# A change to a kernel

A Trainium2 kernel in Tile for eight cores. Each change is traced through the code before it is run; then its result is given, and at the end why.

## The inputs

From the reference program:

~~~python
D_MODEL = 2048
BATCH = 1
SEQ = 256
DEPTH = 1
HEAD_DIM = 128
A_HEADS = D_MODEL // (2 * HEAD_DIM)
A_WIDTH = A_HEADS * HEAD_DIM
DILATED_PAIRS = ((128, 1), (512, 4), (2048, 16))
BLK = 128
ROPE_THETA = 500000.0
A_ROT_DIM = HEAD_DIM // 4
B_HEADS = D_MODEL // (2 * HEAD_DIM)
MLA_Q_RANK = D_MODEL // 4
MLA_KV_RANK = D_MODEL // 4
MLA_NOPE = 128
MLA_ROPE = 64
MLA_V = 128
B_WIDTH = B_HEADS * MLA_V
MIX_WIDTH = A_WIDTH + B_WIDTH
IN_SPLITS = [A_WIDTH, 2 * A_WIDTH, 3 * A_WIDTH, 3 * A_WIDTH + MLA_Q_RANK,
             3 * A_WIDTH + MLA_Q_RANK + MLA_KV_RANK]
IN_COLS = 3 * A_WIDTH + MLA_Q_RANK + MLA_KV_RANK + MLA_ROPE
PEER_HEADS = 8
PEER_N_KEYS = 128
PEER_N_EXPERTS = PEER_N_KEYS ** 2
PEER_TOPK = 16
PEER_KEY_DIM = 256
PEER_CHUNK = 128
DN_ALPHA = (2 * DEPTH) ** 0.25
DN_BETA = (8 * DEPTH) ** -0.25
kernel_name = 'hybrid_dilated_mla_peer_block'
_first_inputs = setup_float32
_narrow_inputs = setup_float32
~~~

The reference program's inputs, by name, type and shape, before any split over the cores:

~~~text
x: bfloat16 [1, 256, 2048]
c: bfloat16 [1, 2048]
w_ada: bfloat16 [1, 2048, 12288]
b_ada: bfloat16 [1, 12288]
w_in: bfloat16 [1, 2048, 4160]
g_q_lat: bfloat16 [1, 512]
g_kv_lat: bfloat16 [1, 512]
w_uq: bfloat16 [1, 512, 1536]
w_uk: bfloat16 [1, 512, 1024]
w_uv: bfloat16 [1, 512, 1024]
g_out_a: bfloat16 [1, 1024]
g_out_b: bfloat16 [1, 1024]
w_o: bfloat16 [1, 2048, 2048]
ln1_g: bfloat16 [1, 2048]
ln1_b: bfloat16 [1, 2048]
w_pq: bfloat16 [1, 2048, 2048]
sub_key_1: bfloat16 [1, 128, 128]
sub_key_2: bfloat16 [1, 128, 128]
u_table: bfloat16 [1, 16384, 2048]
v_table: bfloat16 [1, 16384, 2048]
ln2_g: bfloat16 [1, 2048]
ln2_b: bfloat16 [1, 2048]
~~~

## The kernel

This version passes the check below. Parts that the changes do not touch are left out, as marked.

~~~python
import math
import ml_dtypes
import numpy as np
import concourse.bass as bass
from concourse import mybir
BF = mybir.dt.bfloat16
F32 = mybir.dt.float32
U32 = mybir.dt.uint32
ALU = mybir.AluOpType
ACTF = mybir.ActivationFunctionType
AX = mybir.AxisListType
G8 = [list(range(8))]
ALPHA = 2.0 ** 0.25
NEG = -1.0e30
SHARD8 = ("core_a", "core_b", "hbm")
def input_shard_spec():
    return {
        "u_table": (None, SHARD8, None),
        "v_table": (None, SHARD8, None),
        "w_pq": (None, None, SHARD8),
        "w_uq": (None, None, SHARD8),
        "w_uk": (None, None, SHARD8),
# ... lines 23 to 29 left out
def _constants():
# ... lines 31 to 35 left out
    rope[:32, 0] = np.cos(np.tile(inv_a, 2)[:, None] * t)
    rope[:32, 1] = np.sin(np.tile(inv_a, 2)[:, None] * t)
    rope[:, 2] = np.cos(np.tile(inv_b, 2)[:, None] * t)
    rope[:, 3] = np.sin(np.tile(inv_b, 2)[:, None] * t)
# ... lines 40 to 56 left out
    for i in range(32):
        pb[32 + i, i] = -1
        pb[i, 32 + i] = 1
    iota2 = np.broadcast_to(np.repeat(np.arange(128), 2)[None], (128, 256))
    mats = np.concatenate([eye, np.ones((128, 128)), pa, pb, iota2], 1).astype(bf)
    ioa = np.zeros((8, 128, 32), bf)
    for e in range(8):
        ioa[e] = np.repeat(np.arange(16) + 16 * e, 2)[None]
    io16 = np.broadcast_to(np.arange(16, dtype=np.float32)[None], (128, 16)).copy()
    return rope, masks, cmask, mats, ioa, io16
def kernel(tc, ins, outs):
    nc = tc.nc
    V, S, P, T = nc.vector, nc.scalar, nc.gpsimd, nc.tensor
# ... lines 70 to 76 left out
    pid = nc.sync.partition_id()
    dma = nc.sync.dma_start
    dma2 = nc.scalar.dma_start
    x = ins["x"][0]
    w_ada = ins["w_ada"][0]
    w_in = ins["w_in"][0]
    def dep(a, b, sync=True):
        tc.add_manual_dep(a.ins, b.ins.name, mybir.DependencyInfo(mybir.DependencyClass.Sync if sync else mybir.DependencyClass.NoSync, mybir.DependencyReason.DATA))
    chain = []
    bulk_depth = [3]
    def bulk(out, in_, depth=None):
        depth = depth or bulk_depth[0]
        ld = dma(out=out, in_=in_)
        if len(chain) >= depth:
            dep(ld, chain[-depth])
        chain.append(ld)
        return ld
    def gather(out_ap, in_ap, pattern):
        with tc.collective(replica_groups=G8, shared_outs=[out_ap], sems=1) as cc:
            inc = cc.remote_dma_broadcast_einops(out_ap, in_ap, remote_sem=cc.sems[0], repeat=pattern)
            cc.wait_inc(cc.sems[0], inc, acquire=[out_ap])
    def alltoall(out_ap, in_ap, pattern):
        with tc.collective(replica_groups=G8, shared_outs=[out_ap], sems=1) as cc:
            inc = cc.remote_dma_broadcast_einops(out_ap, in_ap, remote_sem=cc.sems[0], rearrange=pattern)
            cc.wait_inc(cc.sems[0], inc, acquire=[out_ap])
    from contextlib import ExitStack
    with ExitStack() as es:
        per = es.enter_context(tc.tile_pool(name="per", bufs=1))
        psp = es.enter_context(tc.psum_pool(name="ps", bufs=8))
        sm = es.enter_context(tc.tile_pool(name="sm", bufs=2))
        def bank(dt=F32):
            return psp.tile([128, 512 if dt == F32 else 1024], dt, tag="b", name="bk")
        def ptile(shape, dt, name):
            return per.tile(shape, dt, name=name)
        e1_cm = tc.tile_pool(name="e1", bufs=1)
        e1 = e1_cm.__enter__()
        ad_cm = tc.tile_pool(name="ad", bufs=1)
        ad = ad_cm.__enter__()
        e2_cm = tc.tile_pool(name="e2", bufs=1, side="right")
        ea = e2_cm.__enter__()
# ... lines 117 to 120 left out
        V.memset(eps6[:], 1e-6)
        def rsq(dst, src, eps, scale=1.0):
            S.activation(dst, src, ACTF.Ln, bias=eps[:], scale=scale)
            S.activation(dst, dst, ACTF.Exp, scale=-0.5)
        xt = [e1.tile([128, 2048], BF, name="xt%d" % i) for i in range(2)]
        cvec = ptile([16, 128], BF, "cvec")
# ... lines 127 to 132 left out
        for i in range(2):
            dma(out=xt[i][:], in_=x[i * 128:(i + 1) * 128])
        ada = {}
        def load_ada(m):
            w = ad.tile([128, 16, 256], BF, name="ada%d" % m, tag="ada%d" % {1: 0, 0: 1, 2: 2, 4: 0, 3: 1}[m])
            ada[m] = w
            for j in range(2):
                f = bulk if m > 1 else dma
                f(out=w[:, j * 8:(j + 1) * 8], in_=w_ada[j * 1024:(j + 1) * 1024, bass.ds(pid * 256 + m * 2048, 256)].rearrange("(k p) f -> p k f", p=128))
        load_ada(1)
# ... lines 143 to 150 left out
        bvec = ptile([6, 256], BF, "bvec")
        dma(out=bvec[:], in_=ins["b_ada"][0].rearrange("(m f) -> m f", m=6)[:, bass.ds(pid * 256, 256)])
        rope_t = ea.tile([64, 4, 256], F32, name="rope_t")
        masks = ea.tile([128, 2, 256], F32, name="masks")
        cmask = ea.tile([128, 2, 256], BF, name="cmask")
        def load_win(name, off, n, dyn=True):
            w = e1.tile([128, 16, n], BF, name=name)
            src = w_in[:, bass.ds(pid * n + off, n)] if dyn else w_in[:, off:off + n]
            for j in range(2):
                bulk(w[:, j * 8:(j + 1) * 8], src[j * 1024:(j + 1) * 1024].rearrange("(k p) f -> p k f", p=128))
            return w
        w_c = load_win("w_c", 3072, 128)
        w_uq = ea.tile([128, 4, 192], BF, name="w_uq")
        w_uk = ea.tile([128, 4, 128], BF, name="w_uk")
        w_uv = ea.tile([128, 4, 128], BF, name="w_uv")
# ... lines 166 to 175 left out
        xo = ea.tile([128, 2, 256], BF, name="xo")
        bulk(xo[:], x[:, bass.ds(pid * 256, 256)].rearrange("(i p) f -> p i f", p=128))
        def transpose(out_ap, in_ap):
            n = in_ap.shape[0]
            T.transpose(out_ap, in_ap, ident[0:n, 0:n])
# ... lines 181 to 184 left out
        th = ptile([128, 16], F32, "th")
        S.activation(th[:], cT[:], ACTF.Exp, scale=-1.0)
        V.tensor_scalar(th[:], th[:], 1.0, None, ALU.add)
        V.reciprocal(th[:], th[:])
# ... lines 189 to 192 left out
        def mod_cols(pm, col, m):
            for h in range(2):
                for k in range(16):
                    T.matmul(pm[:, 2 * (col + h):2 * (col + h) + 2], lhsT=ada[m][:, k, h * 128:(h + 1) * 128], rhs=cact[:, k], start=(k == 0), stop=(k == 15))
# ... lines 197 to 209 left out
        xnT = e1.tile([128, 16, 256], BF, name="xnT")
        hT = e1.tile([128, 16, 256], BF, name="hT")
        for i in range(2):
            st = sm.tile([128, 4, 6], F32, name="st")
            for j in range(4):
                V.bn_stats(st[:, j], xt[i][:, j * 512:(j + 1) * 512])
            mv = sm.tile([128, 2], F32, name="mv")
# ... lines 217 to 219 left out
            for g in range(2):
                pb = bank(BF)
                for k in range(8):
                    transpose(pb[:, k * 128:(k + 1) * 128], xt[i][:, (g * 8 + k) * 128:(g * 8 + k + 1) * 128])
                (V.tensor_copy if g else S.copy)(xnT[:, g * 8:g * 8 + 8, i * 128:(i + 1) * 128], pb[:].rearrange("p (k t) -> p k t", k=8))
        M1 = ptile([128, 8, 4], F32, "M1")
        gather(M1[:], mod1[:], "R p f -> S p R f")
        for k in range(16):
            sc, sh = M1[:, k // 2, 2 + k % 2:3 + k % 2], M1[:, k // 2, k % 2:1 + k % 2]
            if k % 3 == 2:
                S.activation(hT[:, k], xnT[:, k], ACTF.Identity, bias=sh, scale=sc)
            else:
                V.tensor_scalar(hT[:, k], xnT[:, k], sc, sh, ALU.mult, ALU.add)
        es.enter_context(tc.manual_schedule(engines={mybir.EngineType.PE, mybir.EngineType.DVE, mybir.EngineType.Activation}))
        def proj(out_ap, w, n=128):
            for k in range(16):
                T.matmul(out_ap, lhsT=w[:, k, 0:n], rhs=hT[:, k], start=(k == 0), stop=(k == 15))
        pc = bank()
        proj(pc[:, 0:256], w_c)
        cown = ea.tile([128, 256], F32, name="cown")
        V.tensor_copy(cown[:], pc[:, 0:256])
        call = ea.tile([128, 8, 256], F32, name="call")
        gather(call[:], cown[:], "R p f -> S p R f")
        bulk_depth[0] = 2
        load_ada(2)
        w_o = ea.tile([128, 16, 256], BF, name="w_o")
        for j in range(2):
            bulk(w_o[:, j * 8:(j + 1) * 8], ins["w_o"][0][j * 1024:(j + 1) * 1024].rearrange("(k p) f -> p k f", p=128))
        load_ada(4)
        load_ada(3)
        vT = ptile([128, 28], F32, "vT")
        pb = bank(BF)
        transpose(pb[:, 0:28], vec[:])
        V.tensor_copy(vT[:], pb[:, 0:28])
        w_uq32 = ea.tile([128, 4, 192], F32, name="w_uq32")
        w_uk32 = ea.tile([128, 4, 128], F32, name="w_uk32")
        for k in range(4):
            V.tensor_scalar(w_uk32[:, k], w_uk[:, k], vT[:, 8 + k:9 + k], None, ALU.mult)
        for k in range(4):
            V.tensor_scalar(w_uq32[:, k], w_uq[:, k], vT[:, 4 + k:5 + k], None, ALU.mult)
        lg_, lb_ = vT[:, 0:2], vT[:, 2:4]
        ident32 = ptile([128, 128], F32, "ident32")
        V.tensor_copy(ident32[:], ident)
# ... lines 263 to 266 left out
        IN = 1.0 / 2048
# ... lines 268 to 282 left out
        perm_b32 = ea.tile([64, 64], F32, name="perm_b32")
        V.tensor_copy(perm_b32[:], perm_b[0:64])
        def rope_fix(dst, raw, n, perm, cos, sin):
            w = raw.shape[-1]
            sw = bank()
            T.matmul(sw[0:n, 0:w], lhsT=perm[0:n, 0:n], rhs=raw[0:n], start=True, stop=True)
            t1 = ea.tile([n, w], F32, name="rp1", tag="rp1_%d" % w)
            t2 = ea.tile([n, w], F32, name="rp2", tag="rp2_%d" % w)
            r = w // 256
            cs = cos.unsqueeze(1).broadcast_to([n, r, 256])
            sn = sin.unsqueeze(1).broadcast_to([n, r, 256])
            V.tensor_tensor(t1[:].rearrange("p (r t) -> p r t", r=r), raw[0:n].rearrange("p (r t) -> p r t", r=r), cs, ALU.mult)
            V.tensor_tensor(t2[:].rearrange("p (r t) -> p r t", r=r), sw[0:n, 0:w].rearrange("p (r t) -> p r t", r=r), sn, ALU.mult)
            V.tensor_tensor(dst[0:n], t1[:], t2[:], ALU.add)
        qk = ea.tile([128, 512], BF, name="qk")
        pqk = bank()
        proj(pqk[:, 0:256], w_q)
        proj(pqk[:, 256:512], w_k)
        S.copy(qk[:], pqk[:])
        kn = ea.tile([128, 256], F32, name="kn")
        va = ea.tile([128, 2, 128], BF, name="va")
        qn = ea.tile([128, 256], F32, name="qn")
        qr = ea.tile([64, 256], F32, name="qr")
        kr = ea.tile([64, 256], F32, name="kr")
        rcol = ea.tile([128, 4], F32, name="rcol")
        vb = ea.tile([128, 2, 128], BF, name="vb")
        def score_b(ps, i, nk):
            T.matmul(ps, lhsT=qn[:, i * 128:(i + 1) * 128], rhs=kn[:, 0:nk], start=True, stop=False)
            T.matmul(ps, lhsT=qr[:, i * 128:(i + 1) * 128], rhs=kr[:, 0:nk], start=False, stop=True)
        def score_a(ps, i, nk):
            T.matmul(ps, lhsT=qk[:, i * 128:(i + 1) * 128], rhs=qk[:, 256:256 + nk], start=True, stop=True)
        BR = {"a": (score_a, masks, 128.0 ** -0.5, None, va), "b": (score_b, cmask, 192.0 ** -0.5, rcol, vb)}
        oT = [ea.tile([128, 2, 128], BF, name="oT%d" % i) for i in range(2)]
        G = [ea.tile([128, 8, 2, 128], BF, name="G%d" % i) for i in range(2)]
        ps_, lg_t, pe_t, mx_t, pt_t = {}, {}, {}, {}, {}
        def at_score(br, i):
            ps_[br, i] = bank()
            nk = (i + 1) * 128
            BR[br][0](ps_[br, i][:, 0:nk], i, nk)
        def at_max(br, i):
            _, mask, scale, rq, _ = BR[br]
            nk = (i + 1) * 128
            ps = ps_[br, i]
            lg = lg_t[br, i] = ea.tile([128, 256], F32, name="lg", tag="lg", bufs=4)
            if rq is None:
                V.tensor_tensor(lg[:, 0:nk], ps[:, 0:nk], mask[:, i, 0:nk], ALU.add)
            else:
                V.scalar_tensor_tensor(lg[:, 0:nk], ps[:, 0:nk], rq[:, i:i + 1], mask[:, i, 0:nk], ALU.mult, ALU.add)
            mx = mx_t[br, i] = ea.tile([128, 1], F32, name="mx", tag="mx", bufs=4)
            V.tensor_reduce(mx[:], lg[:, 0:nk], axis=AX.X, op=ALU.max)
            V.tensor_scalar(mx[:], mx[:], -scale, None, ALU.mult)
        def at_exp(br, i):
            scale = BR[br][2]
            nk = (i + 1) * 128
            pe = pe_t[br, i] = ea.tile([128, 256], BF, name="pe", tag="pe", bufs=4)
            l = ea.tile([128, 1], F32, name="l", tag="l", bufs=4)
            S.activation(pe[:, 0:nk], lg_t[br, i][:, 0:nk], ACTF.Exp, bias=mx_t[br, i][:], scale=scale, accum_out=l[:])
            V.reciprocal(l[:], l[:])
            V.tensor_scalar(pe[:, 0:nk], pe[:, 0:nk], l[:], None, ALU.mult)
        def at_tr(br, i):
            nk = (i + 1) * 128
            pb = bank(BF)
            for j in range(i + 1):
                transpose(pb[:, j * 128:(j + 1) * 128], pe_t[br, i][:, j * 128:(j + 1) * 128])
            pt = pt_t[br, i] = ea.tile([128, 2, 128], BF, name="pt", tag="pt", bufs=4)
            (V.tensor_copy if br == "b" else S.copy)(pt[:, 0:i + 1], pb[:, 0:nk].rearrange("p (j q) -> p j q", q=128))
        def at_out(br, i):
            vv = BR[br][4]
            po = bank()
            for j in range(i + 1):
                T.matmul(po[:, 0:128], lhsT=vv[:, j], rhs=pt_t[br, i][:, j], start=(j == 0), stop=(j == i))
            return (S.copy if br == "b" else V.tensor_copy)(oT[i][:, 1 if br == "b" else 0], po[:, 0:128])
        rope_fix(qk[:], qk[:], 32, perm_a, rope_t[0:32, 0], rope_t[0:32, 1])
        pn = bank()
        for k in range(4):
            T.matmul(pn[:, 256:512], lhsT=w_uk32[:, k], rhs=call[:, 4 + k], start=(k == 0), stop=(k == 3))
        csq = ea.tile([128, 8, 256], BF, name="csq")
        S.activation(csq[:, 4:8], call[:, 4:8], ACTF.Square)
        P.tensor_tensor(csq[:, 0:4], call[:, 0:4], call[:, 0:4], ALU.mult)
        ckb = ea.tile([128, 4, 256], BF, name="ckb")
# ... lines 363 to 368 left out
        at_max("a", 1)
        pss = bank()
        for k in range(4):
            T.matmul(pss[:, 0:256], lhsT=ones, rhs=csq[:, 4 + k], start=(k == 0), stop=(k == 3))
        rkb = ea.tile([128, 256], F32, name="rkb")
        rsq(rkb[:], pss[:, 0:256], eps6, 1.0 / 512)
        pqr = bank()
        for k in range(4):
            T.matmul(pqr[0:64, 0:256], lhsT=w_uq32[:, k, 128:192], rhs=call[:, k], start=(k == 0), stop=(k == 3))
        qr_raw = ea.tile([64, 256], F32, name="qr_raw")
        S.copy(qr_raw[:], pqr[0:64, 0:256])
        S.copy(qn[:], pn[:, 0:256])
        at_exp("a", 0)
        V.tensor_tensor(kn[:], pn[:, 256:512], rkb[:], ALU.mult)
        pr = bank()
        proj(pr[0:64, 0:256], w_kr, 64)
        kr_raw = ea.tile([64, 256], F32, name="kr_raw")
        S.copy(kr_raw[:], pr[0:64, 0:256])
        pst = bank()
        for w in range(2):
# ... lines 389 to 397 left out
        for i in range(2):
            for k in range(16):
                T.matmul(pv[:, i * 128:(i + 1) * 128], lhsT=hT[:, k, i * 128:(i + 1) * 128], rhs=w_v[:, k], start=(k == 0), stop=(k == 15))
        S.copy(va[:], pv[:, 0:256].rearrange("p (i e) -> p i e", i=2))
        at_tr("a", 0)
        at_exp("a", 1)
# ... lines 404 to 418 left out
        at_out("b", 0)
        gather(G[0][:].rearrange("p r b t -> p r (b t)"), oT[0][:].rearrange("p b t -> p (b t)"), "R p f -> S p R f")
        at_out("a", 1)
        at_tr("b", 1)
        at_out("b", 1)
        gather(G[1][:].rearrange("p r b t -> p r (b t)"), oT[1][:].rearrange("p b t -> p (b t)"), "R p f -> S p R f")
        mod2 = ptile([128, 3, 2], F32, "mod2")
        def mod_mm(ms):
            pm = bank()
            for n, m in enumerate(ms):
                mod_cols(pm, 2 * n, m)
            return pm
        def mod_ev(pm, n0, ms):
            w = 2 * len(ms)
            V.tensor_reduce(mod2[:, n0:n0 + len(ms)].rearrange("p m h -> p (m h)"), pm[:, 0:2 * w].rearrange("p (c a) -> p c a", a=2), axis=AX.X, op=ALU.add)
            for n, m in enumerate(ms):
                V.tensor_tensor(mod2[:, n0 + n], mod2[:, n0 + n], bada[:, m], ALU.add)
# ... lines 436 to 438 left out
        def own_vectors():
            V.tensor_tensor(gsv[:], lg_, s2v, ALU.mult)
            V.tensor_scalar(ccol[:, :, 0], gsv[:], -1.0, None, ALU.mult)
            V.tensor_tensor(ccol[:, :, 1], lb_, s2v, ALU.mult)
            V.tensor_copy(ccol[:, :, 2], s2v)
            V.tensor_copy(ccol[:, :, 3], e2v)
        xoT = ea.tile([128, 2, 256], F32, name="xoT")
        pb = bank(BF)
        for kk in range(2):
# ... lines 448 to 450 left out
        for k in range(16):
            if k % 3 == 2:
                S.activation(w_o[:, k], w_o[:, k], ACTF.Copy, scale=vT[:, 12 + k:13 + k])
            else:
                V.tensor_scalar(w_o[:, k], w_o[:, k], vT[:, 12 + k:13 + k], None, ALU.mult)
        UP = {}
        def u_tp(i):
            UP[i] = []
            for g in range(2):
                pb = bank(BF)
                for k in range(8):
                    transpose(pb[:, k * 128:(k + 1) * 128], uT[i][:, g * 8 + k])
                UP[i].append(pb)
        def u_te(i, engs):
            for g in range(2):
                dst = uT[i][:, g * 8:(g + 1) * 8]
                src = UP[i][g][:].rearrange("p (k e) -> p k e", k=8)
                (S.copy if engs[g] == "s" else V.tensor_copy)(dst, src)
        def u_transpose(i, engs="vs"):
            u_tp(i)
            u_te(i, engs)
        H = [ptile([128, 16, 128], BF, "H%d" % i) for i in range(2)]
        x1 = [ptile([128, 2, 128], F32, "x1_%d" % i) for i in range(2)]
        zs, SGs, PP, PSS = [], [], [], []
        CF = [(ptile([128, 7], F32, "cf%d" % i), ptile([128, 7], F32, "cg%d" % i)) for i in range(2)]
# ... lines 476 to 480 left out
        STT = V.scalar_tensor_tensor
        SQ, Z2 = {}, {}
        def mix_sq(hf):
            sq = ea.tile([128, 8, 256], BF, name="sq", tag="sq", bufs=2)
            Gf = G[hf][:].rearrange("p r b t -> p r (b t)")
            S.activation(sq[:, 0:3], Gf[:, 0:3], ACTF.Square)
            V.tensor_tensor(sq[:, 3:8], Gf[:, 3:8], Gf[:, 3:8], ALU.mult)
            SQ[hf] = sq
        def mix_mm(hf):
            sq = SQ[hf]
            pp = bank()
            for br in range(2):
                for kk in range(2):
                    o = pp[:, (br * 2 + kk) * 128:(br * 2 + kk + 1) * 128]
                    for h in range(8):
                        T.matmul(o, lhsT=w_o[:, br * 8 + h, kk * 128:(kk + 1) * 128], rhs=G[hf][:, h, br], start=(h == 0), stop=(h == 7))
            pss = bank()
            for h in range(8):
                T.matmul(pss[:, 0:256], lhsT=ones, rhs=sq[:, h], start=(h == 0), stop=(h == 7))
            PP.append(pp)
            PSS.append(pss)
        def mix_z(hf):
            rs = ea.tile([128, 2, 128], F32, name="rs", tag="rs", bufs=2)
            rsq(rs[:].rearrange("p b t -> p (b t)"), PSS[hf][:, 0:256], eps6, 1.0 / 1024)
            m = ea.tile([128, 2, 2, 128], F32, name="mm", tag="mm", bufs=2)
            V.tensor_tensor(m[:], PP[hf][:].rearrange("p (b k t) -> p b k t", b=2, k=2), rs[:].unsqueeze(2).broadcast_to([128, 2, 2, 128]), ALU.mult)
            V.tensor_tensor(m[:, 0], m[:, 0], m[:, 1], ALU.add)
            z = ea.tile([128, 2, 128], F32, name="z", tag="z", bufs=2)
            for kk in range(2):
                V.scalar_tensor_tensor(z[:, kk], m[:, 0, kk], g1v[:, kk:kk + 1], xoT[:, kk, hf * 128:(hf + 1) * 128], ALU.mult, ALU.add)
            z2 = ea.tile([128, 2, 128], F32, name="z2", tag="z2", bufs=2)
            S.activation(z2[:], z[:], ACTF.Square)
            zs.append(z)
            Z2[hf] = z2
        def mix_stats(hf):
            z, z2 = zs[hf], Z2[hf]
            pst = bank()
            for kk in range(2):
                T.matmul(pst[:, 0:4], lhsT=z[:, kk], rhs=rz[:, kk, 0:4], start=(kk == 0), stop=(kk == 1))
            for kk in range(2):
                T.matmul(pst[:, 4:6], lhsT=z2[:, kk], rhs=rz[:, kk, 4:6], start=(kk == 0), stop=(kk == 1))
            V.tensor_copy(pay[hf][:, 0:6], pst[:, 0:6])
            SG = ea.tile([128, 8, 11], F32, name="SG%d" % hf)
            gather(SG[:], pay[hf][:], "R p f -> S p R f")
            SGs.append(SG)
        def make_h2(hf):
            z, SG = zs[hf], SGs[hf]
            Tt = sm.tile([128, 11], F32, name="Tt")
            V.tensor_reduce(Tt[:], SG[:].rearrange("p r f -> p f r"), axis=AX.X, op=ALU.add)
            mu = Tt[:, 0:1]
            q = sm.tile([128, 12], F32, name="q")
            cf, cf2 = CF[hf]
            c = [q[:, j:j + 1] for j in range(12)]
            STT(c[0], mu, mu, Tt[:, 4:5], ALU.mult, ALU.subtract)
            V.tensor_scalar(c[0], c[0], 0.0, None, ALU.min)
            rsq(c[1], c[0], eps5, -1.0)
            zg = ea.tile([128, 2, 128], F32, name="zg", tag="zg", bufs=2)
            for kk in range(2):
                S.activation(zg[:, kk], z[:, kk], ACTF.Identity, scale=gsv[:, kk:kk + 1])
            STT(q[:, 2:5], Tt[:, 6:9], mu, Tt[:, 1:4], ALU.mult, ALU.subtract)
            STT(c[5], c[4], mu, Tt[:, 5:6], ALU.mult, ALU.add)
            r = c[1]
            STT(c[6], c[5], r, c[3], ALU.mult, ALU.subtract)
            STT(c[7], c[6], r, Tt[:, 10:11], ALU.mult, ALU.add)
            STT(c[8], c[2], r, Tt[:, 9:10], ALU.mult, ALU.subtract)
            STT(c[9], c[8], c[8], c[7], ALU.mult, ALU.subtract)
            V.tensor_scalar(c[9], c[9], 0.0, None, ALU.min)
            rsq(cf[:, 1:2], c[9], eps5, -1.0)
            r2 = cf[:, 1:2]
            V.tensor_tensor(cf2[:, 4:5], mu, r, ALU.mult)
            V.tensor_copy(cf2[:, 6:7], r)
            V.tensor_tensor(cf[:, 6:7], r, r2, ALU.mult)
            V.tensor_tensor(cf[:, 0:1], cf2[:, 4:5], r2, ALU.mult)
            V.tensor_tensor(cf[:, 2:3], c[8], r2, ALU.mult)
            pcf = bank()
            T.matmul(pcf[0:6, 0:128], lhsT=cf[:, 0:6], rhs=ident32[:], start=True, stop=True)
            cfT = sm.tile([6, 128], F32, name="cfT")
            S.copy(cfT[:], pcf[0:6, 0:128])
            pA = bank()
            T.matmul(pA[:, 0:128], lhsT=cf[:, 6:7].broadcast_to([128, 128]), rhs=ident32[:], start=True, stop=True)
            pcr = bank()
            for kk in range(2):
                T.matmul(pcr[:, kk * 128:(kk + 1) * 128], lhsT=rows[:, kk * 128:(kk + 1) * 128], rhs=cfT[:], start=True, stop=True)
            V.tensor_tensor(zg[:], zg[:], pA[:, 0:128].unsqueeze(1).broadcast_to([128, 2, 128]), ALU.mult)
            h2 = ea.tile([128, 2, 128], BF, name="h2", tag="h2", bufs=2)
            V.tensor_tensor(h2[:], zg[:], pcr[:, 0:256].rearrange("p (k t) -> p k t", k=2), ALU.add)
            gather(H[hf][:].rearrange("p (r k) t -> p r (k t)", r=8), h2[:].rearrange("p k t -> p (k t)"), "R p f -> S p R f")
        def make_x1(hf):
            z, cf2 = zs[hf], CF[hf][1]
            pcf = bank()
            T.matmul(pcf[0:6, 0:128], lhsT=cf2[:, 0:6], rhs=ident32[:], start=True, stop=True)
            cfT2 = sm.tile([6, 128], F32, name="cfT2")
            S.copy(cfT2[:], pcf[0:6, 0:128])
            pA = bank()
            T.matmul(pA[:, 0:128], lhsT=cf2[:, 6:7].broadcast_to([128, 128]), rhs=ident32[:], start=True, stop=True)
            pcr = bank()
            for kk in range(2):
                T.matmul(pcr[:, kk * 128:(kk + 1) * 128], lhsT=rows[:, kk * 128:(kk + 1) * 128], rhs=cfT2[:], start=True, stop=True)
            for kk in range(2):
                STT(x1[hf][:, kk], z[:, kk], lg_[:, kk:kk + 1], pA[:, 0:128], ALU.mult, ALU.mult)
            V.tensor_tensor(x1[hf][:], x1[hf][:], pcr[:, 0:256].rearrange("p (k t) -> p k t", k=2), ALU.add)
        pcn = bank()
        for kk in range(2):
# ... lines 584 to 589 left out
        pm43 = mod_mm((4, 3))
        ad_cm.__exit__(None, None, None)
        e1_cm.__exit__(None, None, None)
        u_cm = tc.tile_pool(name="u", bufs=1, reuse_waits="tile")
        up = u_cm.__enter__()
        uT = []
        w_pq = ptile([128, 16, 256], BF, "w_pq")
        sk = ptile([128, 2, 128], BF, "sk")
        uld = []
        for i in range(16):
            ut = up.tile([128, 16, 128], BF, name="uT%d" % i)
            uT.append(ut)
            for j in range(2):
                bulk(out=ut[:, j * 8:(j + 1) * 8].rearrange("p k e -> p (k e)"), in_=ins["u_table"][0][i * 128:(i + 1) * 128, j * 1024:(j + 1) * 1024])
            if i == 3:
                for j in range(2):
                    bulk(w_pq[:, j * 8:(j + 1) * 8], ins["w_pq"][0][j * 1024:(j + 1) * 1024].rearrange("(k p) f -> p k f", p=128))
                bulk(sk[:, 0], ins["sub_key_1"][0])
                bulk(sk[:, 1], ins["sub_key_2"][0])
        mix_z(0)
        mod_ev(pm43, 1, (4, 3))
        own_vectors()
        mix_sq(1)
        mix_stats(0)
        prow = bank()
        for kk in range(2):
            T.matmul(prow[0:6, kk * 128:(kk + 1) * 128], lhsT=ccol[:, kk], rhs=ident32[:], start=True, stop=True)
        rows = ptile([6, 256], F32, "rows")
        S.copy(rows[:], prow[0:6, 0:256])
        mix_mm(1)
        make_h2(0)
        u_tp(0)
        mix_z(1)
        u_te(0, "vs")
        mix_stats(1)
        u_transpose(1)
        skT = ptile([128, 2, 128], BF, "skT")
        pb = bank(BF)
        for i in range(2):
            transpose(pb[:, i * 128:(i + 1) * 128], sk[:, i])
        V.tensor_copy(skT[:], pb[:, 0:256].rearrange("p (a b) -> p a b", a=2))
        LA, GP, GEL, VT, WW, MM2, LN, IOA = [], [], [], [], [], [], [], []
        def query(hf):
            pq = bank()
            for e in range(2):
                for k in range(16):
                    T.matmul(pq[:, e * 128:(e + 1) * 128], lhsT=w_pq[:, k, e * 128:(e + 1) * 128], rhs=H[hf][:, k], start=(k == 0), stop=(k == 15))
            qT = sm.tile([128, 2, 128], BF, name="qT")
            S.copy(qT[:], pq[:, 0:256].rearrange("p (e t) -> p e t", e=2))
            pss = bank()
            for e in range(2):
                T.matmul(pss[:, e * 128:(e + 1) * 128], lhsT=qT[:, e], rhs=skT[:, e], start=True, stop=True)
            return pss
        def route_a(pss):
            v16 = sm.tile([128, 2, 16], F32, name="v16")
            i16 = sm.tile([128, 2, 16], U32, name="i16")
            ss = sm.tile([128, 256], F32, name="ss")
            S.copy(ss[:], pss[:, 0:256])
            def top16(vals, idx, src, tmp):
                V.max(vals[:, 0:8], src)
                V.max_index(idx[:, 0:8], vals[:, 0:8], src)
                V.match_replace(tmp, vals[:, 0:8], src, NEG)
                V.max(vals[:, 8:16], tmp)
                V.max_index(idx[:, 8:16], vals[:, 8:16], tmp)
            for e in range(2):
                tmp = sm.tile([128, 128], F32, name="tkt")
                top16(v16[:, e], i16[:, e], ss[:, e * 128:(e + 1) * 128], tmp[:])
            cand = sm.tile([128, 16, 16], F32, name="cand")
            V.tensor_tensor(cand[:], v16[:, 0].unsqueeze(2).broadcast_to([128, 16, 16]), v16[:, 1].unsqueeze(1).broadcast_to([128, 16, 16]), ALU.add)
            cv = sm.tile([128, 16], F32, name="cv")
            ci = sm.tile([128, 16], U32, name="ci")
            ctmp = sm.tile([128, 256], F32, name="ctmp")
            top16(cv[:], ci[:], cand[:].rearrange("p a b -> p (a b)"), ctmp[:])
            ncv = sm.tile([128, 1], F32, name="ncv")
            V.tensor_scalar(ncv[:], cv[:, 0:1], -1.0, None, ALU.mult)
            return v16, i16, cv, ci, ncv
        def route_b(rt):
            v16, i16, cv, ci, ncv = rt
            gs = sm.tile([128, 1], F32, name="gs")
            ge = sm.tile([128, 16], F32, name="ge")
            S.activation(ge[:], cv[:], ACTF.Exp, bias=ncv[:], accum_out=gs[:])
            ab = sm.tile([128, 2, 16], U32, name="ab")
            V.tensor_scalar(ab[:, 0], ci[:], 4, None, ALU.logical_shift_right)
            V.tensor_scalar(ab[:, 1], ci[:], 15, None, ALU.bitwise_and)
            abf = sm.tile([128, 2, 16], F32, name="abf")
            V.tensor_copy(abf[:], ab[:])
            i16f = sm.tile([128, 2, 16], F32, name="i16f")
            V.tensor_copy(i16f[:], i16[:])
            pk = sm.tile([128, 3, 16], BF, name="pk")
            for e in range(2):
                eq = sm.tile([128, 16, 16], F32, name="eq")
                V.tensor_tensor(eq[:], abf[:, e].unsqueeze(2).broadcast_to([128, 16, 16]), IOA[1][:].unsqueeze(1).broadcast_to([128, 16, 16]), ALU.is_equal)
                V.tensor_tensor(eq[:], eq[:], i16f[:, e].unsqueeze(1).broadcast_to([128, 16, 16]), ALU.mult)
                V.tensor_reduce(pk[:, e], eq[:], axis=AX.X, op=ALU.max)
            V.reciprocal(gs[:], gs[:])
            V.tensor_scalar(pk[:, 2], ge[:], gs[:], None, ALU.mult)
            return pk
        def route_send(hf, pk):
            pb = bank(BF)
            for c in range(3):
                transpose(pb[0:16, c * 128:(c + 1) * 128], pk[:, c])
            ikt = LA[0].tile([16, 384], BF, name="ikt%d" % hf)
            V.tensor_copy(ikt[:], pb[0:16, 0:384])
            ik = LA[0].tile([128, 384], BF, name="ik%d" % hf)
            gather(ik[:], ikt[:], "R p f -> S (R p) f")
            return ik
        PU = {}
        def expert_in(hf, g):
            pu = bank()
            for ii in range(4):
                i = g * 4 + ii
                for k in range(16):
                    T.matmul(pu[:, ii * 128:(ii + 1) * 128], lhsT=uT[i][:, k], rhs=H[hf][:, k], start=(k == 0), stop=(k == 15))
            PU[hf, g] = pu
        def act(hf, g):
            pu = PU[hf, g]
            S.activation(GEL[hf][:, g * 4:g * 4 + 4].rearrange("p i t -> p (i t)"), pu[:], ACTF.Gelu)
        AB = {}
        def onehot_a(hf, ik):
            A = LA[0].tile([128, 64, 16, 2], BF, name="A", tag="A")
            i1 = ik[:, 0:128].rearrange("p (g t) -> p g t", t=2).unsqueeze(2).broadcast_to([128, 64, 16, 2])
            gg = ik[:, 256:384].rearrange("p (g t) -> p g t", t=2).unsqueeze(2).broadcast_to([128, 64, 16, 2])
            ioab = IOA[0][:].rearrange("p (i t) -> p i t", t=2).unsqueeze(1).broadcast_to([128, 64, 16, 2])
            V.tensor_tensor(A[:], ioab, i1, ALU.is_equal)
            V.tensor_tensor(A[:], A[:], gg, ALU.mult)
            AB[hf] = (A, ik)
        def onehot_b(hf, c, ik):
                B = LA[0].tile([128, 16, 128, 2], BF, name="B%d" % hf, tag="B", bufs=2)
                i2 = ik[:, 128 + c * 32:128 + (c + 1) * 32].rearrange("p (g t) -> p g t", t=2).unsqueeze(2).broadcast_to([128, 16, 128, 2])
                V.tensor_tensor(B[:], iota2.unsqueeze(1).broadcast_to([128, 16, 128, 2]), i2, ALU.is_equal)
                return B
        def gates(hf, c, B):
                A = AB[hf][0]
                pg = bank()
                pgv = pg[:].rearrange("p (i t) -> p i t", i=16)
                for t in range(32):
                    T.matmul(pgv[:, :, t], lhsT=B[:, t // 2, :, t % 2], rhs=A[:, c * 16 + t // 2, :, t % 2], start=True, stop=True)
                V.tensor_tensor(WW[hf][:, :, c * 32:(c + 1) * 32], pgv, GEL[hf][:, :, c * 32:(c + 1) * 32], ALU.mult)
        SF = [[None, None], [None, None]]
        RF = [[None, None], [None, None]]
        def expert_out(hf, kk, g):
            if g == 0:
                SF[hf][kk] = GP[0].tile([128, 8, 128], BF, name="SF", tag="SF", bufs=2)
                RF[hf][kk] = GP[0].tile([128, 8, 128], BF, name="RF", tag="RF", bufs=4)
            s = SF[hf][kk]
            pw = bank()
            for j in range(4):
                k = (g * 4 + j) * 2 + kk
                for i in range(16):
                    T.matmul(pw[:, j * 128:(j + 1) * 128], lhsT=VT[i][:, k * 128:(k + 1) * 128], rhs=WW[hf][:, i], start=(i == 0), stop=(i == 15))
            first = None
            for j in range(4):
                k = (g * 4 + j) * 2 + kk
                if j % 2:
                    S.activation(s[:, g * 4 + j], pw[:, j * 128:(j + 1) * 128], ACTF.Copy, scale=MM2[0][:, k:k + 1])
                else:
                    e = V.tensor_scalar(s[:, g * 4 + j], pw[:, j * 128:(j + 1) * 128], MM2[0][:, k:k + 1], None, ALU.mult)
                    first = first or e
            if g == 1:
                alltoall(RF[hf][kk][:], s[:].rearrange("p s f -> p (s f)"), "R p (S f) -> S p R f")
            return first
        def final(hf):
            py = bank()
            for kk in range(2):
                o = py[:, kk * 128:(kk + 1) * 128]
                T.matmul(o, lhsT=x1[hf][:, kk], rhs=aid32[:], start=True, stop=False)
                for r in range(8):
                    T.matmul(o, lhsT=RF[hf][kk][:, r], rhs=ident, start=False, stop=(r == 7))
            st = GP[0].tile([128, 6], F32, name="yst", tag="yst", bufs=2)
            V.bn_stats(st[:], py[:, 0:256])
            SY = GP[0].tile([128, 8, 6], F32, name="SY", tag="SY", bufs=2)
            gather(SY[:], st[:], "R p f -> S p R f")
            mv = sm.tile([128, 2], F32, name="mvf")
            V.bn_aggr(mv[:], SY[:])
            rsq(mv[:, 1:2], mv[:, 1:2], eps5)
            t = GP[0].tile([128, 256], F32, name="ft", tag="ft", bufs=2)
            V.scalar_tensor_tensor(t[:], py[:, 0:256], mv[:, 0:1], LN[0][:], ALU.subtract, ALU.mult)
            yo = GP[0].tile([128, 256], BF, name="yo", tag="yo", bufs=2)
            yi = V.scalar_tensor_tensor(yo[:], t[:], mv[:, 1:2], LN[1][:], ALU.mult, ALU.add)
            YG = GP[0].tile([128, 8, 256], BF, name="YG", tag="YG", bufs=2)
            gather(YG[:], yo[:], "R p f -> S p R f")
            dma(out=outs[0][0, hf * 128:(hf + 1) * 128], in_=YG[:].rearrange("p r f -> p (r f)"))
            return yi
        ioa = ptile([128, 32], BF, "ioa")
        dma(out=ioa[:], in_=ioa_d[bass.ds(pid, 1)].rearrange("e p f -> (e p) f"))
        io16 = ptile([128, 16], F32, "io16")
        dma(out=io16[:], in_=io16_d[:])
        IOA.extend((ioa, io16))
        pss = query(0)
        u_transpose(2)
        make_h2(1)
        ra0 = route_a(pss)
        u_transpose(3, "ss")
        make_x1(0)
        make_x1(1)
        e2_cm.__exit__(None, None, None)
        la = es.enter_context(tc.tile_pool(name="late", bufs=1, side="right", reuse_waits="tile"))
        ada5 = la.tile([128, 16, 256], BF, name="ada5", tag="B", bufs=2)
        for j in range(2):
            bulk(ada5[:, j * 8:(j + 1) * 8], w_ada[j * 1024:(j + 1) * 1024, bass.ds(pid * 256 + 5 * 2048, 256)].rearrange("(k p) f -> p k f", p=128))
        ada[5] = ada5
        lnG = ptile([128, 256], BF, "lnG")
        lnB = ptile([128, 256], BF, "lnB")
        bulk(lnG[:], ins["ln2_g"][0:1].broadcast_to([128, 256]))
        bulk(lnB[:], ins["ln2_b"][0:1].broadcast_to([128, 256]))
        vt = []
        for i in range(16):
            w = la.tile([128, 2048], BF, name="vt%d" % i)
            bulk(w[:], ins["v_table"][0][i * 128:(i + 1) * 128])
            vt.append(w)
        VT.extend(vt)
        LA.append(la)
        LN.extend((lnG, lnB))
        gel = [la.tile([128, 16, 128], BF, name="gel%d" % i) for i in range(2)]
        GEL.extend(gel)
        W = [la.tile([128, 16, 128], BF, name="W0"), None]
        WW.extend(W)
        expert_in(0, 0)
        u_transpose(4, "ss")
        u_transpose(5, "ss")
        pss = query(1)
        rb0 = route_b(ra0)
        u_transpose(6, "ss")
        u_transpose(7, "ss")
        expert_in(0, 1)
        ra1 = route_a(pss)
        u_transpose(8, "ss")
        u_transpose(9, "ss")
        ik0 = route_send(0, rb0)
        u_transpose(10, "ss")
        u_transpose(11, "ss")
        expert_in(0, 2)
        rb1 = route_b(ra1)
        act(0, 0)
        act(0, 1)
        act(0, 2)
        u_transpose(12, "ss")
        u_transpose(13, "ss")
        u_transpose(14, "ss")
        u_transpose(15, "ss")
        expert_in(0, 3)
        act(0, 3)
        onehot_a(0, ik0)
        ik1 = route_send(1, rb1)
        pm = bank()
        mod_cols(pm, 0, 5)
        mod5 = ptile([128, 2], F32, "mod5")
        V.tensor_reduce(mod5[:], pm[:, 0:4].rearrange("p (c a) -> p c a", a=2), axis=AX.X, op=ALU.add)
        V.tensor_tensor(mod5[:], mod5[:], bada[:, 5], ALU.add)
        M2 = ptile([128, 16], F32, "M2")
        MM2.append(M2)
        gather(M2[:].rearrange("p (r k) -> p r k", k=2), mod5[:], "R p f -> S p R f")
        Bs = [onehot_b(0, 0, ik0), onehot_b(0, 1, ik0)]
        expert_in(1, 0)
        act(1, 0)
        gates(0, 0, Bs[0])
        Bs.append(onehot_b(0, 2, ik0))
        expert_in(1, 1)
        act(1, 1)
        gates(0, 1, Bs[1])
        Bs.append(onehot_b(0, 3, ik0))
        expert_in(1, 2)
        act(1, 2)
        gates(0, 2, Bs[2])
        B1 = [onehot_b(1, 0, ik1)]
        expert_in(1, 3)
        act(1, 3)
        tc.keep_in_program_order(S.preload_act_table_set("natural_log_exp_and_others"))
        gates(0, 3, Bs[3])
        u_cm.__exit__(None, None, None)
        gp = es.enter_context(tc.tile_pool(name="g", bufs=1, reuse_waits="tile"))
        GP.append(gp)
        WW[1] = gp.tile([128, 16, 128], BF, name="W1")
        onehot_a(1, ik1)
        B1.append(onehot_b(1, 1, ik1))
        expert_out(0, 0, 0)
        expert_out(0, 0, 1)
        gates(1, 0, B1[0])
        B1.append(onehot_b(1, 2, ik1))
        gates(1, 1, B1[1])
        B1.append(onehot_b(1, 3, ik1))
        expert_out(0, 1, 0)
        gates(1, 2, B1[2])
        gates(1, 3, B1[3])
        expert_out(0, 1, 1)
        expert_out(1, 0, 0)
        yo = final(0)
        expert_out(1, 0, 1)
        first = expert_out(1, 1, 0)
        expert_out(1, 1, 1)
        final(1)
~~~

## The check

Each version is built for the chip and then run in the instruction-level simulator with its race detector on. The run must end, and the outputs must be finite and agree with the reference within bounds. A version can fail by a data race, a semaphore race, a deadlock, NaN or inf, wrong values, a read of memory that it has not written, or a refusal by the build. The simulator fills memory that was never written with NaN and refuses most reads of bytes that still belong to an earlier tile. Tile gives a tile its slot at its first write; tiles of one tag take their slots in the order in which the code first writes them, while other ready work may be reordered; a deadlock over slots is found when the kernel is built.

## Change 1, to the kernel above

~~~diff
--- before.py
+++ after.py
@@ -240,7 +240,7 @@
         V.tensor_copy(cown[:], pc[:, 0:256])
         call = ea.tile([128, 8, 256], F32, name="call")
         gather(call[:], cown[:], "R p f -> S p R f")
-        bulk_depth[0] = 2
+        bulk_depth[0] = 3
         load_ada(2)
         w_o = ea.tile([128, 16, 256], BF, name="w_o")
         for j in range(2):
@@ -606,6 +606,7 @@
                     bulk(w_pq[:, j * 8:(j + 1) * 8], ins["w_pq"][0][j * 1024:(j + 1) * 1024].rearrange("(k p) f -> p k f", p=128))
                 bulk(sk[:, 0], ins["sub_key_1"][0])
                 bulk(sk[:, 1], ins["sub_key_2"][0])
+        u_tp(0)
         mix_z(0)
         mod_ev(pm43, 1, (4, 3))
         own_vectors()
@@ -618,11 +619,11 @@
         S.copy(rows[:], prow[0:6, 0:256])
         mix_mm(1)
         make_h2(0)
-        u_tp(0)
         mix_z(1)
         u_te(0, "vs")
         mix_stats(1)
         u_transpose(1)
+        u_transpose(2)
         skT = ptile([128, 2, 128], BF, "skT")
         pb = bank(BF)
         for i in range(2):
@@ -694,13 +695,14 @@
             gather(ik[:], ikt[:], "R p f -> S (R p) f")
             return ik
         PU = {}
-        def expert_in(hf, g):
-            pu = bank()
-            for ii in range(4):
+        def expert_in(hf, g, sub=range(4)):
+            if (hf, g) not in PU:
+                PU[hf, g] = bank()
+            pu = PU[hf, g]
+            for ii in sub:
                 i = g * 4 + ii
                 for k in range(16):
                     T.matmul(pu[:, ii * 128:(ii + 1) * 128], lhsT=uT[i][:, k], rhs=H[hf][:, k], start=(k == 0), stop=(k == 15))
-            PU[hf, g] = pu
         def act(hf, g):
             pu = PU[hf, g]
             S.activation(GEL[hf][:, g * 4:g * 4 + 4].rearrange("p i t -> p (i t)"), pu[:], ACTF.Gelu)
@@ -737,17 +739,10 @@
                 k = (g * 4 + j) * 2 + kk
                 for i in range(16):
                     T.matmul(pw[:, j * 128:(j + 1) * 128], lhsT=VT[i][:, k * 128:(k + 1) * 128], rhs=WW[hf][:, i], start=(i == 0), stop=(i == 15))
-            first = None
-            for j in range(4):
-                k = (g * 4 + j) * 2 + kk
-                if j % 2:
-                    S.activation(s[:, g * 4 + j], pw[:, j * 128:(j + 1) * 128], ACTF.Copy, scale=MM2[0][:, k:k + 1])
-                else:
-                    e = V.tensor_scalar(s[:, g * 4 + j], pw[:, j * 128:(j + 1) * 128], MM2[0][:, k:k + 1], None, ALU.mult)
-                    first = first or e
+            sc = MM2[0][:].rearrange("p (r k) -> p r k", k=2)[:, g * 4:g * 4 + 4, kk].unsqueeze(2).broadcast_to([128, 4, 128])
+            V.tensor_tensor(s[:, g * 4:g * 4 + 4], pw[:].rearrange("p (j t) -> p j t", j=4), sc, ALU.mult)
             if g == 1:
                 alltoall(RF[hf][kk][:], s[:].rearrange("p s f -> p (s f)"), "R p (S f) -> S p R f")
-            return first
         def final(hf):
             py = bank()
             for kk in range(2):
@@ -767,8 +762,12 @@
             yo = GP[0].tile([128, 256], BF, name="yo", tag="yo", bufs=2)
             yi = V.scalar_tensor_tensor(yo[:], t[:], mv[:, 1:2], LN[1][:], ALU.mult, ALU.add)
             YG = GP[0].tile([128, 8, 256], BF, name="YG", tag="YG", bufs=2)
-            gather(YG[:], yo[:], "R p f -> S p R f")
-            dma(out=outs[0][0, hf * 128:(hf + 1) * 128], in_=YG[:].rearrange("p r f -> p (r f)"))
+            n = 2 if hf else 1
+            w = 128 // n
+            for c in range(n):
+                sl = slice(c * w, (c + 1) * w)
+                gather(YG[sl], yo[sl], "R p f -> S p R f")
+                dma(out=outs[0][0, hf * 128 + c * w:hf * 128 + (c + 1) * w], in_=YG[sl].rearrange("p r f -> p (r f)"))
             return yi
         ioa = ptile([128, 32], BF, "ioa")
         dma(out=ioa[:], in_=ioa_d[bass.ds(pid, 1)].rearrange("e p f -> (e p) f"))
@@ -776,12 +775,10 @@
         dma(out=io16[:], in_=io16_d[:])
         IOA.extend((ioa, io16))
         pss = query(0)
-        u_transpose(2)
+        u_transpose(3)
+        u_transpose(4, "sv")
         make_h2(1)
         ra0 = route_a(pss)
-        u_transpose(3, "ss")
-        make_x1(0)
-        make_x1(1)
         e2_cm.__exit__(None, None, None)
         la = es.enter_context(tc.tile_pool(name="late", bufs=1, side="right", reuse_waits="tile"))
         ada5 = la.tile([128, 16, 256], BF, name="ada5", tag="B", bufs=2)
@@ -805,26 +802,27 @@
         W = [la.tile([128, 16, 128], BF, name="W0"), None]
         WW.extend(W)
         expert_in(0, 0)
-        u_transpose(4, "ss")
         u_transpose(5, "ss")
+        u_transpose(6, "ss")
+        u_transpose(7, "ss")
         pss = query(1)
         rb0 = route_b(ra0)
-        u_transpose(6, "ss")
-        u_transpose(7, "ss")
         expert_in(0, 1)
+        make_x1(0)
         ra1 = route_a(pss)
         u_transpose(8, "ss")
         u_transpose(9, "ss")
         ik0 = route_send(0, rb0)
         u_transpose(10, "ss")
         u_transpose(11, "ss")
+        make_x1(1)
         expert_in(0, 2)
         rb1 = route_b(ra1)
         act(0, 0)
         act(0, 1)
-        act(0, 2)
         u_transpose(12, "ss")
         u_transpose(13, "ss")
+        act(0, 2)
         u_transpose(14, "ss")
         u_transpose(15, "ss")
         expert_in(0, 3)
@@ -851,11 +849,11 @@
         expert_in(1, 2)
         act(1, 2)
         gates(0, 2, Bs[2])
+        gates(0, 3, Bs[3])
         B1 = [onehot_b(1, 0, ik1)]
         expert_in(1, 3)
         act(1, 3)
         tc.keep_in_program_order(S.preload_act_table_set("natural_log_exp_and_others"))
-        gates(0, 3, Bs[3])
         u_cm.__exit__(None, None, None)
         gp = es.enter_context(tc.tile_pool(name="g", bufs=1, reuse_waits="tile"))
         GP.append(gp)
@@ -875,6 +873,6 @@
         expert_out(1, 0, 0)
         yo = final(0)
         expert_out(1, 0, 1)
-        first = expert_out(1, 1, 0)
+        expert_out(1, 1, 0)
         expert_out(1, 1, 1)
         final(1)
~~~

### Trace

1. Hunks in the diff's order.
 - `bulk_depth[0]` is 3 after the `call` gather. It touches only the added edges between loads.
 - `u_tp(0)` moves ahead of `mix_z(0)`, so two PSUM banks are held longer.
 - `u_transpose(2)` moves before `skT`.
 - `expert_in` gains `sub` and takes its bank on the first call for a key.
 - `expert_out` replaces four scalings by one `V.tensor_tensor` and drops `first`.
 - `final(1)` gathers and stores `YG` in two partition halves.
 - Transposes 3 and 4 precede `make_h2(1)`. Both `make_x1` calls move behind `e2_cm.__exit__`.
 - Transposes 5 to 7 are regrouped, and `act(0, 2)` follows transpose 13.
 - `gates(0, 3, Bs[3])` moves ahead of `onehot_b(1, 0, ik1)`.
 - The `first =` binding goes away.

2. Bulk depth. `dep(ld, chain[-depth])` ties each load to the third earlier load instead of the second. Every edge points backwards in `chain`, so no cycle arises. A consumer's wait on its own tile does not rest on this edge. Closed.

3. Early `u_tp(0)`: who fills `uT[0]`? The `bulk` calls in the loop just above write both column halves before the transposes read them. The bytes of pool `u` come from `e1` and `ad`. The last printed reader of `ad` is `mod_mm((4, 3))`, before both exits. PE may wait longer here, but the loads need nothing later on PE.

4. Banks around it: can the pool of eight run out? Before `u_tp(0)` the live banks are `PP[0]`, `PSS[0]`, `pm43` and possibly `pcn`, whose evacuation lies in omitted lines. With two more that is six. `mix_z(0)` and `mod_ev` then free three. In `make_h2(0)` the live set is two `UP` banks, `PP[1]`, `PSS[1]`, `pcf`, `pA` and `pcr`: seven of eight.
 A strict rotation would hand `pcr` the slot of `UP[0][0]`. In the passing kernel, however, `PU[0,0]` already lives through transposes 4 to 11, which take sixteen banks, so a slot comes from the free set. `u_te(0, "vs")` later frees both banks. No cycle.

5. Transposes 2, 3 and 4. `u_te` writes `uT[i]` from `UP[i]` after the PE reads of the same half, a tracked write after read. For i = 2, 3, 4 the loads were issued in the loop. The string `"sv"` gives `S.copy` for g = 0 and `V.tensor_copy` for g = 1. Live banks after `query(0)` are `pss` plus at most four, then three in `make_h2(1)`. The engines run in program order and each pair of transpose banks drains by itself. Closed.

6. `expert_in`: does a second call accumulate onto an old bank? The keys run over (0,0) to (0,3) and (1,0) to (1,3), each called once, with `sub` at its default of four. For `ii = 0` the columns are 0:128, for `ii = 3` 384:512, and each 16-step group closes before the next opens. `start=(k == 0)` on a later group clears only written-bits, and by the Trainium skill's PSUM page data of finished groups stays. The arithmetic is as before.

7. `expert_out`: is the broadcast indexed right? `M2` is [128, 16], viewed as r = 8, k = 2. For g = 0, kk = 1 the slice takes columns 1, 3, 5, 7. The old index `(g * 4 + j) * 2 + kk` gives 1, 3, 5, 7. For g = 1, kk = 0 both give 8, 10, 12, 14. The shape becomes [128, 4, 128], equal to `pw` viewed with j = 4 and to `s[:, g * 4:g * 4 + 4]`. There is one PSUM input and one SBUF input, and the output is bf16 in SBUF. The Trainium skill's PSUM page allows one PSUM tensor input on VectorE, so the operands are legal. `M2` is gathered well before. The alltoall at g = 1 still follows both halves.

8. `final(1)`: n = 2 and w = 64. Rows 0:64 of `yo` go to `YG[0:64]`, rows 64:128 to `YG[64:128]`, and output rows are 128:192 and 192:256. Together they cover the old range once. Each `gather` has its own collective and `cc.sems[0]`, acquires its own half, and each store reads that half only. For `final(0)`, n = 1 gives the old call. The partition count is not a new kind of operand: `ikt` is sent with 16 partitions. Closed.

9. `make_x1` after `e2_cm.__exit__`: which operands belong to the closed pool? `x1`, `cf2`, `rows`, `ident32` and `lg_` come from `per`, and `cfT2` from `sm`. But `z = ea.tile(..., tag="z", bufs=2)` is in `ea`, and `STT(x1[hf][:, kk], z[:, kk], ...)` reads it while `late` reuses that side. Nothing printed rewrites tag `z`: two buffers, two calls to `mix_z`.
 What protects `z` from `late`? A tile's release depends on all of its accessors, generated after the whole kernel is traced, and `late` has `reuse_waits="tile"`. A `vt` load over `z` then waits for `make_x1`, on the DMA queue only. `make_x1` needs none of the `late` tiles.

10. Could that wait close a cycle on one engine? `gel` is first written by `act(0, 0)`, after `make_x1(1)`. `W0` is first written by `gates`, later still. `ada5` and `vt` are DMA destinations whose first readers, `mod_cols(pm, 0, 5)` and `expert_out`, come later. The exception is `ikt`: `route_send(0, rb0)` writes it by `V.tensor_copy` before `make_x1(1)`. If its 768 bytes lie over the second `z`, VectorE waits on itself.
 In allocation order, `late` puts 16 KiB of `B`, 64 KiB of `vt`, 8 KiB of `gel` and 4 KiB of `W0` ahead, so `ikt` starts near 92 KiB. The printed `ea` tiles ahead of `z` sum to roughly 85 to 90 KiB. Lines left out may add tiles, so the overlap cannot be settled. It is a narrow possibility, not a shown fault.

11. Banks around the moved `make_x1`. At `make_x1(0)` the live banks are `PU[0,0]`, `PU[0,1]`, `pss` and three of its own: six. At `make_x1(1)` they are two `PU` and three, plus up to two from a draining transpose: seven. `cf2` was completed in `make_h2`, and outside `make_x1`, `x1` is first read in `final`. No shortage.

12. `act(0, 2)` after transpose 13: `PU[0,2]` is held with `PU[0,0]` and `PU[0,1]` until the ScalarE queue passes the two earlier acts. Transposes 12 and 13 drain on ScalarE before it and do not need that bank. `gates(0, 3)` needs `GEL[0]`, complete after `act(0, 3)`, and `Bs[3]`, built earlier. Reading `Bs[3]` sooner frees a `B` slot before `onehot_b(1, 0, ik1)`. WW[0] columns 96:128 are still written before `expert_out(0, 0, 0)`. Closed.

13. Weighing. The arithmetic, shapes and bank counts close. The riskiest new access is the read of `z` after its pool is closed. It is covered by releases that follow every accessor together with `reuse_waits="tile"`. The residue is a build-time cycle if `ikt` falls on the second `z`, or a builder that rejects the late read. Neither follows from the printed lines, so a pass is the likelier outcome, with moderate confidence.

Verdict before the run: it passes the check (chance of passing: 57 in 100).

### Result

The version deadlocked.

~~~text
concourse.bass_interp.DeadlockException: Deadlock detected!
Tile bk_1847 (needed by I-1848, InstMatmult from kernel.py::180) is waiting for a slot of tag 'b' of pool 'ps' (bufs=8); all of that tag's slots are held by bk_1347, bk_1531, bk_1676, bk_1731, bk_1733, bk_1739, bk_1827, bk_1836.
If the tiles on a line above must be live at the same time, raise bufs= for their tag or give some of them another tag.
Core 0, ins I-1301, BassTilePoolBoundary (release boundary of pool e2) from kernel.py::782 deadlocked waiting for instruction I-1736, InstTensorScalarPtr from kernel.py::580 to complete in instruction I-1301
Core 0, ins I-1301, BassTilePoolBoundary (release boundary of pool e2) from kernel.py::782 deadlocked waiting for instruction I-1737, InstTensorScalarPtr from kernel.py::580 to complete in instruction I-1301
Core 0, ins I-1301, BassTilePoolBoundary (release boundary of pool e2) from kernel.py::782 deadlocked waiting for instruction I-3418, BassTileRelease from test.py::541 to start in instruction I-1301
Core 0, ins I-1302, BassTilePoolBoundary (alloc boundary of pool late) from kernel.py::783 deadlocked waiting for instruction I-1301, BassTilePoolBoundary (release boundary of pool e2) from kernel.py::782 to start in instruction I-1302
Core 0, ins I-1306, InstDMACopy from kernel.py::89 deadlocked waiting for instruction I-1302, BassTilePoolBoundary (alloc boundary of pool late) from kernel.py::783 to complete in instruction I-1306
Core 0, ins I-1307, InstDMACopy from kernel.py::89 deadlocked waiting for instruction I-1302, BassTilePoolBoundary (alloc boundary of pool late) from kernel.py::783 to complete in instruction I-1307
Core 0, ins I-1307, InstDMACopy from kernel.py::89 deadlocked waiting for instruction I-1306, InstDMACopy from kernel.py::89 to start in instruction I-1307
Core 0, ins I-1311, InstDMACopy from kernel.py::89 deadlocked waiting for instruction I-1306, InstDMACopy from kernel.py::89 to complete in instruction I-1311
[cut]
~~~

## Trying a fix

Step 10 found it. Counted from `bk_1347` (`PU[0,0]`), `bk_1676` is the bank of `route_send(0, rb0)`, and I-1736 and I-1737, for which I-1301 waits, are the `STT` pair of `make_x1(1)`. A repair must put that pair ahead of the `ikt` copy on VectorE; moving the call keeps it after `e2_cm.__exit__`.

~~~diff
--- before.py
+++ after.py
@@ -813,8 +813,8 @@
         u_transpose(8, "ss")
         u_transpose(9, "ss")
+        make_x1(1)
         ik0 = route_send(0, rb0)
         u_transpose(10, "ss")
         u_transpose(11, "ss")
-        make_x1(1)
         expert_in(0, 2)
         rb1 = route_b(ra1)
~~~

The last reads of `z` now precede every VectorE or ScalarE write to a `late` tile, so the boundary can release without the `ikt` copy. At the moved call the two `PU` banks stay live beside three of its own; `pss`, the banks of `make_x1(0)` and transposes 8 and 9 drain without any `late` tile. The remaining risk is a later fault that this build never reached, such as the halved gathers in `final(1)`. A pass is likely. Chance of passing: 82 in 100.

The patched version passed the check.

The run confirms that the two-line move ends the deadlock and hides no second fault from the check; it was not run on a chip. It cures the fault and gives up only the place of `make_x1(1)` behind `route_send(0, rb0)` and transposes 10 and 11. "A repair must put that pair ahead" is too strong: allocating `z` outside `e2` would by the code serve too. "Step 10 found it" also goes too far: that step named the pair, but tied the wait to an address overlap and called it "not a shown fault".

## Why change 1 failed

The rule is the message's: the new pool's boundary waits for the closed pool's last accessors, despite `reuse_waits="tile"`. A write into `late` that stands ahead of such an accessor on a manually ordered engine can therefore never run. The printed part of the message shows this boundary holding loads of `ada5`; that it holds the `ikt` copy too is read from `bk_1676`, the bank which that copy reads and which is still held, and from the patch. Before the change both `make_x1` calls preceded `e2_cm.__exit__` and every `late` write, so the boundary had nothing to wait for behind itself.

On a chip. The build stops while the instructions are being ordered, so no program exists and nothing reaches a chip.

The trace in hindsight. Step 10 reached the right pair, `ikt` before `make_x1(1)` on VectorE, then dismissed it as "a narrow possibility". It assumed that a wait arises only where the bytes of `ikt` lie over the second `z`, and left the matter to an address sum. The printed order already held the warning: a tile of the closed pool is read after `e2_cm.__exit__`, with a VectorE write into the pool opened in its place standing before that read.

Step 9 looked only at a `vt` load over `z`. For such a load "on the DMA queue only" holds, but `ikt` has a VectorE writer, and by the message the loads of `ada5` wait for the boundary too.

Step 11 left `pb` of `route_send` out of the live banks.

Step 12's order on ScalarE holds, but it did not ask whether the queue gets that far: `act(0, 0)` and `act(0, 1)` stand ahead of transposes 12 and 13 and write `gel`, which waits for the same boundary. The banks of transpose 12 therefore stayed held in the failing version.

Step 13 held the read of `z` to be covered by `reuse_waits="tile"` and made the cycle depend on where `ikt` falls. The boundary waits for the read wherever `ikt` lies. The patched version still reads `z` after the exit and passes, so the late read alone is not the fault.

To carry over. When a read of a pool's tile is moved past that pool's exit, list the writes into the pool opened in its place that precede the read on the same manually ordered engine, and those that the read depends on through another engine or a held slot. A boundary that waits for the read closes a cycle through such a write, so an address sum does not clear it.
